# A change to a kernel

A Trainium2 kernel in Tile. Each change is traced through the code before it is run; then its result is given, and at the end why.

## The inputs

From the reference program:

~~~python
D_MODEL = 1024
BATCH = 1
SEQ = 256
DEPTH = 1
GMLP_WIDTH = D_MODEL
GMLP_GROUPS = 4
GMLP_CHUNK = 128
N_HEADS = 8
HEAD_DIM = D_MODEL // N_HEADS
ATTN_WIDTH = N_HEADS * HEAD_DIM
MOBA_BLOCK = 256
MOBA_TOPK = 3
MOBA_QCHUNK = 16
N_EXPERTS = 32
TOP_K = 4
D_EXPERT = D_MODEL
SWIGLU_LIMIT = 7.0
SWIGLU_ALPHA = 1.702
MOE_BLOCK = 256
LN_EPS = 1e-5
DEEPNORM_ALPHA = (2 * DEPTH) ** 0.25
DEEPNORM_BETA = (8 * DEPTH) ** -0.25
IN_SPLITS = (GMLP_WIDTH, GMLP_WIDTH, ATTN_WIDTH, ATTN_WIDTH, ATTN_WIDTH, D_MODEL, D_MODEL)
IN_COLS = sum(IN_SPLITS)
kernel_name = "hybrid_gmlp_moba_moe_deepnorm"
_drawn_inputs = setup_inputs
def setup_inputs(seed: int = 0) -> dict:
    key = jax.random.key(seed)
    ks = jax.random.split(key, 24)
    f32 = jnp.float32
    def nrm(k, shape, scale):
        return jax.random.normal(k, shape, f32) * scale
    D, L, E, F = D_MODEL, DEPTH, N_EXPERTS, D_EXPERT
    C, G = GMLP_CHUNK, GMLP_GROUPS
    return {
        "x": nrm(ks[0], (BATCH, SEQ, D), 1.0),
        "ln_in_g": 1.0 + nrm(ks[1], (D,), 0.02),
        "ln_in_b": nrm(ks[2], (D,), 0.02),
        "w_in": nrm(ks[3], (L, D, IN_COLS), D ** -0.5),
        "gmlp_ln_g": 1.0 + nrm(ks[4], (L, GMLP_WIDTH), 0.02),
        "gmlp_ln_b": nrm(ks[5], (L, GMLP_WIDTH), 0.02),
        "w_spatial": nrm(ks[6], (L, G, C, C), C ** -0.5),
        "b_spatial": 1.0 + nrm(ks[7], (L, G, C), 0.02),
        "w_branch_a": nrm(ks[8], (L, GMLP_WIDTH, D), GMLP_WIDTH ** -0.5),
        "w_branch_b": nrm(ks[9], (L, ATTN_WIDTH, D), ATTN_WIDTH ** -0.5),
        "w_out": nrm(ks[10], (L, D, D), DEEPNORM_BETA * D ** -0.5),
        "ln_mix_g": 1.0 + nrm(ks[11], (L, D), 0.02),
        "ln_mix_b": nrm(ks[12], (L, D), 0.02),
        "w_router": nrm(ks[13], (L, D, E), D ** -0.5),
        "b_router": nrm(ks[14], (L, E), 0.01),
        "w_up": nrm(ks[15], (L, E, D, 2 * F), D ** -0.5),
        "b_up": nrm(ks[16], (L, E, 2 * F), 0.01),
        "w_down": nrm(ks[17], (L, E, F, D), DEEPNORM_BETA * F ** -0.5),
        "b_down": nrm(ks[18], (L, E, D), 0.01),
        "ln_ffn_g": 1.0 + nrm(ks[19], (L, D), 0.02),
        "ln_ffn_b": nrm(ks[20], (L, D), 0.02),
    }
def setup_inputs(seed=0):
    import zlib
    import numpy as np
    out = dict(_drawn_inputs(seed))
    spreads = {}
    factors = {'gmlp_ln_g': 74.075,
     'gmlp_ln_b': 79.767,
     'b_spatial': 58.538,
     'b_router': 3.477,
     'b_up': 8.0,
     'b_down': 8.0,
     'ln_ffn_g': 23.04,
     'ln_ffn_b': 23.807}
    for name, (base, spread) in spreads.items():
        noise = np.random.default_rng([zlib.crc32(name.encode()), seed]).standard_normal(out[name].shape)
        drawn = base * np.exp(spread * noise) if base else spread * noise
        out[name] = __import__('jax').numpy.asarray(drawn.astype(out[name].dtype))
    for name, factor in factors.items():
        out[name] = (out[name] * factor).astype(out[name].dtype)
    return out
~~~

## The kernel

This version passes the check below. Parts that the changes do not touch are left out, as marked.

~~~python
from contextlib import ExitStack
import concourse.bass as bass
import concourse.tile as tile
from concourse import mybir
from concourse._compat import with_exitstack
FT = mybir.dt.float32
FR = mybir.dt.float32r
BF = mybir.dt.bfloat16
I32 = mybir.dt.int32
U32 = mybir.dt.uint32
AF = mybir.ActivationFunctionType
OP = mybir.AluOpType
AX = mybir.AxisListType
PSUM = bass.MemoryType.PSUM
P = 128
D = 1024
T = 2
NC = 8
H = 8
HD = 128
G = 4
NE = 32
TOPK = 4
CAP = 32
WHOLE = range(4, 30)
RESIDUAL_AT, NORM_AT = 6, 16
W1, W2, W3 = 3, 6, 4
POOL_U = (0, 1, 3)
MS = {mybir.EngineType.PE}
STARTS = {mybir.EngineType.PE, mybir.EngineType.DVE, mybir.EngineType.Activation}
SINGLE = (2, 3) + tuple(range(5, 24, 2)) + (27, 30, 31)
TRIPLE = (8, 14, 20)
N2, N3 = 15, 3
BLOCKS = [1 if p in SINGLE else 3 if p in TRIPLE else 2 for p in range(NE)]
CODES = [100, 101] + [0] * (NE - 2)
for blocks, lo in ((3, 0), (2, N3), (1, N2)):
    for i, p in enumerate([p for p in range(2, NE) if BLOCKS[p] == blocks]):
        CODES[p] = lo + i
assert sorted(CODES[2:]) == list(range(NE - 2))
GRP = 8
NOV = 32
NB = NE + NOV
EPS = 1e-5
LIMIT = 7.0
SW_ALPHA = 1.702
ALPHA = 2.0 ** 0.25
@with_exitstack
def tile_kernel(ctx: ExitStack, tc: tile.TileContext, x, ln_in_g, ln_in_b, w_in, gmlp_ln_g, gmlp_ln_b,
                w_spatial, b_spatial, w_branch_a, w_branch_b, w_out, ln_mix_g, ln_mix_b, w_router,
                b_router, w_up, b_up, w_down, b_down, ln_ffn_g, ln_ffn_b, out):
    nc = tc.nc
    keep = ctx.enter_context(tc.tile_pool(name="keep", bufs=1))
    ringp = ctx.enter_context(tc.tile_pool(name="ring", bufs=1))
    small = ctx.enter_context(tc.tile_pool(name="small", bufs=2))
    s1 = ExitStack()
    bank = {"pool": s1.enter_context(tc.tile_pool(name="psum1", bufs=1, space=PSUM)), "mm": 4, "tp": 2, "at": 2}
    def ps_mm():
        return bank["pool"].tile([P, 512], FT, name="mm", bufs=bank["mm"])
    def ps_tp():
        return bank["pool"].tile([P, 512], FT, name="tp", bufs=bank["tp"])
    def ps_at():
        return bank["pool"].tile([P, 512], FT, name="at", bufs=bank["at"])
    def bcast(src, n):
        return bass.AP(tensor=src.tensor, offset=src.offset, ap=[[0, P], [1, n]])
    x_t = x[0].rearrange("(t p) d -> p t d", p=P)
    out_t = out[0].rearrange("(t p) d -> p t d", p=P)
    R = [ringp.tile([P, 8192], FT, name=f"R{i}") for i in range(4)]
    xn = keep.tile([P, T, D], FT, name="xn")
    acc = keep.tile([P, T, D], FT, name="acc")
    for t in range(T):
        nc.sync.dma_start(xn[:, t], x_t[:, t])
    ident = keep.tile([P, P], FT, name="ident")
    nc.vector.memset(ident, 1.0)
    nc.gpsimd.affine_select(ident, ident, pattern=[[-1, P]], compare_op=OP.is_equal, fill=0.0, base=0,
                            channel_multiplier=1)
    mhalf = keep.tile([P, 1], FT, name="mhalf")
    nc.vector.memset(mhalf, -0.5)
    lnrow = keep.tile([2 * NC, P], FT, name="lnrow")
    nc.scalar.dma_start(lnrow[:NC], ln_in_g.rearrange("(c p) -> c p", p=P))
    nc.scalar.dma_start(lnrow[NC:], ln_in_b.rearrange("(c p) -> c p", p=P))
    lm = keep.tile([P, 2, NC], FT, name="lm")
    wr = keep.tile([P, NC, NE], FT, name="wr")
    rb = keep.tile([P, NE], FT, name="rb")
    bup_h = keep.tile([P, 512], FR, name="bup_h")
    bup_l = keep.tile([P, 512], FR, name="bup_l")
    def sub(r, lo, shape):
        n = shape[0] * shape[1] if len(shape) == 2 else shape[0]
        v = R[r][:, lo:lo + n]
        if len(shape) == 2:
            v = v.rearrange("p (a b) -> p a b", a=shape[0])
        return v
    piece_v = [sub(0, 0, (8, 512)), sub(0, 4096, (8, 512)), sub(1, 0, (8, 512))]
    G1 = sub(1, 4096, (T, D))
# ... lines 94 to 117 left out
    def load_piece(i):
        src = mats[i // 2][:, (i % 2) * 512:(i % 2) * 512 + 512].rearrange("(c p) n -> p c n", p=P)
        dst = piece_v[i % 3]
        if i == 0:
            for j in range(4):
                nc.sync.dma_start(dst[:, 2 * j:2 * j + 2], src[:, 2 * j:2 * j + 2])
        else:
            nc.sync.dma_start(dst, src)
# ... lines 126 to 133 left out
    order = [(p, k + h) for k, p in steps for h in "01"]
    i = order.index((2, "a0"))
    order[i:i + 4] = order[i + 2:i + 4] + order[i:i + 2]
    ring = {}
    expert_at = {0: 0, 1: 1}
    dyn = {}
    def half(slot):
        return R[slot // 2][:, slot % 2 * 4096:slot % 2 * 4096 + 4096]
    done = []
    def load_next(slot):
        done.append(slot)
        if len(ring) == len(order):
            return
        p, k = order[len(ring)]
        n = 2 if p in WHOLE else 1
        if len(done) < n:
            return
        slots = done[-n:]
        done.clear()
        for i, to in enumerate(slots):
            ring[p, k[0] + str(int(k[1]) + i)] = to
        if p not in expert_at:
            expert_at[p] = nc.values_load(dyn["ids"][0:1, p:p + 1], engines=[mybir.EngineType.SP], min_val=0,
                                          max_val=NE - 1)
        e, h = expert_at[p], int(k[1])
        if n == 2:
            assert h == 0 and slots[0] % 2 == 0 and slots[1] == slots[0] + 1
            to = R[slots[0] // 2]
        else:
            to = half(slot)
        if k[0] == "d":
            src = wd[e] if isinstance(e, int) else wd[bass.ds(e, 1)].rearrange("o p h n -> (o p) h n")
            if n == 2:
                to = to.rearrange("p (h n) -> p h n", h=2)
            else:
                src = src[:, h]
        else:
            src = wu[e] if isinstance(e, int) else wu[bass.ds(e, 1)].rearrange("o p n -> (o p) n")
            lo = 8192 * (k[0] == "b") + 4096 * h
            src = src[:, lo:lo + 4096 * n]
        if len(ring) == len(order):
            for j in range(4):
                nc.sync.dma_start(to[:, j * 1024:(j + 1) * 1024], src[:, j * 1024:(j + 1) * 1024])
        else:
            nc.sync.dma_start(to, src)
    for i in range(3):
        load_piece(i)
    sp1 = s1.enter_context(tc.tile_pool(name="s1", bufs=1))
    nc.sync.dma_start(ws_raw, w_spatial[0].rearrange("g t s -> t g s"))
    nc.sync.dma_start(bs_raw, b_spatial[0])
    nc.sync.dma_start(gmlp_gb[:, 0], bcast(gmlp_ln_g, D))
    nc.sync.dma_start(gmlp_gb[:, 1], bcast(gmlp_ln_b, D))
    nc.sync.dma_start(lnin_gb[:, 0], bcast(ln_in_g, D))
    nc.sync.dma_start(lnin_gb[:, 1], bcast(ln_in_b, D))
    nc.sync.dma_start(lm[:, 0], ln_mix_g[0].rearrange("(p c) -> p c", c=NC))
    nc.sync.dma_start(lm[:, 1], ln_mix_b[0].rearrange("(p c) -> p c", c=NC))
    nc.sync.dma_start(wr, w_router[0].rearrange("(p c) e -> p c e", c=NC))
    nc.sync.dma_start(rb, bcast(b_router[0], NE))
    nc.sync.dma_start(bup, b_up[0].rearrange("e (n f) -> (e n) f", f=512))
    mask1 = sp1.tile([P, 256], FT, name="mask1")
    nc.gpsimd.memset(mask1, 0.0)
    nc.gpsimd.affine_select(mask1, mask1, pattern=[[-1, 256]], compare_op=OP.is_ge, fill=-3.0e38, base=128,
                            channel_multiplier=1)
    hTh = sp1.tile([P, NC, 256], FR, name="hTh")
    hTl = sp1.tile([P, NC, 256], FR, name="hTl")
    yTh = sp1.tile([P, NC, 256], FR, name="yTh")
    yTl = sp1.tile([P, NC, 256], FR, name="yTl")
    def ln_stats(src):
        st = small.tile([P, 2, 6], FT, name="st")
        for j in range(2):
            nc.vector.bn_stats(st[:, j], src[:, j * 512:(j + 1) * 512])
        mv = small.tile([P, 4], FT, name="mv")
        nc.vector.bn_aggr(mv[:, 0:2], st)
        nc.vector.tensor_scalar(mv[:, 2:3], mv[:, 1:2], EPS, None, op0=OP.add)
        nc.gpsimd.tensor_tensor(mv[:, 3:4], mv[:, 2:3], mhalf, op=OP.pow)
        def finish(dst):
            nc.vector.tensor_scalar(dst, src, mv[:, 0:1], mv[:, 3:4], op0=OP.subtract, op1=OP.mult)
        return finish
    def ln_norm(src, dst):
        ln_stats(src)(dst)
    def split_psum(ps, hi, lo):
        nc.scalar.activation(hi, ps, AF.Copy)
        nc.vector.tensor_tensor(lo, ps, hi.bitcast(FT), op=OP.subtract)
    lnc = sp1.tile([P, 2, NC], FT, name="lnc")
    def first_T(j):
        ps = ps_tp() if j < 2 else ps_at()
        for t in range(T):
            for i in range(2):
                c = 2 * j + i
                o = i * 256 + t * P
                nc.tensor.transpose(ps[:, o:o + P], xn[:, t, c * P:(c + 1) * P], ident)
        for i in range(2):
            c = 2 * j + i
# ... lines 227 to 234 left out
    bsT = sp1.tile([P, G], FT, name="bsT")
    def constants():
        iota = dict(allow_small_or_imprecise_dtypes=True)
        k = {}
        k["iota_e"] = keep.tile([P, NE], FT, name="iota_e")
        nc.gpsimd.iota(k["iota_e"], pattern=[[1, NE]], base=0, channel_multiplier=0, **iota)
        k["iota_s"] = keep.tile([P, 3 * CAP], FT, name="iota_s")
        nc.gpsimd.iota(k["iota_s"], pattern=[[1, 3 * CAP]], base=1, channel_multiplier=0, **iota)
        k["ones"] = keep.tile([P, P], BF, name="ones")
        nc.vector.memset(k["ones"], 1.0)
        k["before"] = keep.tile([P, P], BF, name="before")
        nc.gpsimd.affine_select(k["before"], k["ones"], pattern=[[1, P]], compare_op=OP.is_gt, fill=0.0, base=0,
                                channel_multiplier=-1)
        k["iota_p"] = keep.tile([P, 1], FT, name="iota_p")
        nc.gpsimd.iota(k["iota_p"], pattern=[[0, 1]], base=0, channel_multiplier=1, **iota)
        k["rows"] = keep.tile([P, P], FT, name="rows_of")
        nc.gpsimd.iota(k["rows"].rearrange("p (n s) -> p n s", n=4), pattern=[[-1, 4], [0, CAP]], base=0,
                       channel_multiplier=1, **iota)
        k["onesf"] = keep.tile([2 * NE, P], FT, name="onesf")
        nc.vector.memset(k["onesf"], 1.0)
        k["rev_e"] = keep.tile([NE, NE], FT, name="rev_e")
        nc.gpsimd.iota(k["rev_e"], pattern=[[-1, NE]], base=NE - 1, channel_multiplier=0, **iota)
        k["rev_p"] = keep.tile([NE, 1], FT, name="rev_p")
        nc.gpsimd.iota(k["rev_p"], pattern=[[0, 1]], base=NE - 1, channel_multiplier=-1, **iota)
        k["ranked"] = keep.tile([NE, 1], FT, name="ranked")
        nc.vector.tensor_scalar(k["ranked"], k["iota_p"][:NE], 1.5, None, op0=OP.is_gt)
        k["fixed"] = keep.tile([NE, 1], FT, name="fixed")
        nc.vector.tensor_scalar(k["fixed"], k["iota_p"][:NE], 100.0, None, op0=OP.add)
        nc.vector.scalar_tensor_tensor(k["fixed"], k["iota_p"][:NE], 1.5, k["fixed"], op0=OP.is_lt, op1=OP.mult)
        k["code_of"] = keep.tile([NE, NE], FT, name="code_of")
        for p in range(NE):
            nc.gpsimd.memset(k["code_of"][:, p:p + 1], float(CODES[p]))
        k["slots"] = keep.tile([NE, 8], FT, name="slots")
        nc.gpsimd.iota(k["slots"], pattern=[[CAP, 8]], base=0, channel_multiplier=0, **iota)
        k["number"] = keep.tile([NE, NOV], FT, name="number")
        nc.gpsimd.iota(k["number"], pattern=[[1, NOV]], base=0, channel_multiplier=0, **iota)
        return k
    def router_prep():
        ps = ps_at()
        for c in range(NC):
            nc.tensor.matmul(ps[:, :NE], lm[:, 1, c:c + 1].to_broadcast([P, P]), wr[:, c], start=c == 0, stop=c == NC - 1)
        nc.vector.tensor_tensor(rb, ps[:, :NE], rb, op=OP.add)
        wrg = wr
        nc.vector.tensor_tensor(wrg, wr, lm[:, 0, :, None].to_broadcast([P, NC, NE]), op=OP.mult)
        return wrg
    def split_bias():
        nc.scalar.activation(bup_h, bup, AF.Copy)
        nc.gpsimd.tensor_tensor(bup_l, bup, bup_h.bitcast(FT), op=OP.subtract)
    def spatial_prep():
        ps = ps_tp()
        for g in range(G):
            nc.tensor.transpose(ps[:, g * P:(g + 1) * P], ws_raw[:, g], ident)
        nc.scalar.activation(wsT, ps.rearrange("p (g s) -> p g s", g=G), AF.Copy)
        ps = ps_tp()
        nc.tensor.transpose(ps[:, :G], bs_raw, ident[:G, :G])
        nc.vector.tensor_copy(bsT, ps[:, :G])
    def to_T(src, dh, dl, halves=(0, 1)):
        for hf in halves:
            for t in range(T):
                ps = ps_tp()
                for i in range(4):
                    c = 4 * hf + i
                    nc.tensor.transpose(ps[:, i * P:(i + 1) * P], src[:, t, c * P:(c + 1) * P], ident)
                v = ps.rearrange("p (c q) -> p c q", c=4)
                split_psum(v, dh[:, 4 * hf:4 * hf + 4, t * P:(t + 1) * P], dl[:, 4 * hf:4 * hf + 4, t * P:(t + 1) * P])
    def gmlp_norm():
        for t in range(T):
            ln_norm(va[:, t], va[:, t])
            nc.gpsimd.tensor_tensor(va[:, t], va[:, t], gmlp_gb[:, 0], op=OP.mult)
            nc.gpsimd.tensor_tensor(va[:, t], va[:, t], gmlp_gb[:, 1], op=OP.add)
    def spatial():
# ... lines 306 to 317 left out
        to_T(ua, yTh, yTl)
    def qk_T(src, dst, hf):
        for j in range(2):
            ps = ps_tp()
            for i in range(2):
                hd = 4 * hf + 2 * j + i
                for t in range(T):
                    o = i * 256 + t * P
                    nc.tensor.transpose(ps[:, o:o + P], src[:, t, hd * HD:(hd + 1) * HD], ident)
            hd = 4 * hf + 2 * j
            nc.scalar.activation(dst[:, hd:hd + 2], ps.rearrange("p (h q) -> p h q", h=2), AF.Copy)
    nmax = sp1.tile([P, 2, H], FT, name="nmax")
    ssum = sp1.tile([P, 2, H], FT, name="ssum")
    srec = sp1.tile([P, 2, H], FT, name="srec")
    SCALE = HD ** -0.5
# ... lines 333 to 381 left out
    def split(u):
        if u >= len(units):
            return
        i, j = units[u]
        w = piece_v[i % 3][:, 2 * j:2 * j + 2]
        hi = sp1.tile([P, 2, 512], FR, name="whi", bufs=3)
        lo = sp1.tile([P, 2, 512], FR, name="wlo", bufs=3)
        nc.scalar.activation(hi, w, AF.Copy)
        eng = nc.gpsimd if u in POOL_U else nc.vector
        eng.tensor_tensor(lo, w, hi.bitcast(FT), op=OP.subtract)
        wsplit[u] = (hi, lo)
    def evac(i, ps, ts=range(T)):
# ... lines 394 to 418 left out
    LOOK = 2
    def product(i, first=None):
        a_h, a_l = {"A": (yTh, yTl), "B": (yTh, yTl)}.get(names[i // 2], (hTh, hTl))
        ps = [ps_mm(), ps_mm()]
# ... lines 423 to 439 left out
        ps = ps_at()
# ... lines 441 to 451 left out
    for i in range(n_pieces):
        nm, hf = names[i // 2], i % 2
        ps = product(i) if i else ps0
        if 0 < i < n_pieces - 1:
            evac(i, ps)
        if i == n_pieces - 2:
            z_st = [small.tile([P, 2, 6], FT, name="st") for _ in range(T)]
# ... lines 459 to 478 left out
        if nm == "k":
            qk_T(k_s, kT, hf)
            if hf == 1:
                scores()
        if nm == "A" and hf == 1:
            attend()
            for slot in (4, 5, 6, 7):
                load_next(slot)
        if nm == "B":
            to_T(G1, hTh, hTl, (hf,))
        if i >= n_pieces - 3:
            for slot in ((2, 3), (0,), (1,))[i - n_pieces + 3]:
                load_next(slot)
    chain = ExitStack()
    chain.enter_context(tc.manual_schedule(engines=STARTS))
    mvs = [small.tile([P, 4], FT, name="mv") for _ in range(T)]
    def z_scale(t):
        nc.vector.tensor_scalar(mvs[t][:, 2:3], mvs[t][:, 1:2], EPS, None, op0=OP.add)
        nc.gpsimd.tensor_tensor(mvs[t][:, 3:4], mvs[t][:, 2:3], mhalf, op=OP.pow)
    evac(n_pieces - 1, ps, [0])
    nc.vector.bn_stats(z_st[0][:, 1], acc[:, 0, 512:])
    evac(n_pieces - 1, ps, [1])
    nc.vector.bn_aggr(mvs[0][:, 0:2], z_st[0])
    nc.vector.bn_stats(z_st[1][:, 1], acc[:, 1, 512:])
    z_scale(0)
    nc.vector.bn_aggr(mvs[1][:, 0:2], z_st[1])
    z_scale(1)
    s1.close()
    bank.update(pool=ctx.enter_context(tc.tile_pool(name="psum2", bufs=1, space=PSUM, reuse_waits="tile")), mm=2, tp=1,
                at=1)
    def ps_ac():
        return bank["pool"].tile([P, 1024], FT, name="ac", bufs=2)
    sp2 = ctx.enter_context(tc.tile_pool(name="s2", bufs=1, reuse_waits="tile"))
    xT = [sp2.tile([P, NC, GRP * CAP], FT, name=f"xT{i}") for i in range(2)]
    hT2 = xT[1]
    g_bc = sp2.tile([P, D], FT, name="g_bc")
    nc.sync.dma_start(g_bc, bcast(ln_mix_g[0], D))
    low, up = 0, 64
    tables = sp2.tile([P, D + T * P], FT, name="tables")
    gT = tables[:NE + 1, :T * P].rearrange("p (t q) -> p t q", t=T)
    rkT = tables[:NE, T * P:2 * T * P].rearrange("p (t q) -> p t q", t=T)
    bd = tables[up:up + NE + 1, :D]
    gD = tables[up:up + NE + 1, D:].rearrange("p (t q) -> p t q", t=T)
    gates = sp2.tile([P, T, NE + 1], FT, name="gates")
    nc.gpsimd.memset(gates[:, :, NE], ALPHA)
    iota_s, iota_p = const["iota_s"], const["iota_p"]
    def one_hot(dst, n, rank):
        nc.vector.tensor_scalar(dst, iota_s[:, :n], rank, None, op0=OP.is_equal)
    def gather(pt, dst, w, js=range(4), turns=False):
        for j in js:
            ps = (ps_at if turns and j % 2 == 0 else ps_tp)()
            for i in range(2):
                c = 2 * j + i
                for t in range(T):
                    nc.tensor.matmul(ps[:, i * w:(i + 1) * w], zn[:, t, c * P:(c + 1) * P], pt[:, t, :w],
                                     start=t == 0, stop=t == T - 1)
            for i in range(2):
                c = 2 * j + i
                if i:
                    nc.vector.tensor_scalar(dst[:, c, :w], ps[:, i * w:(i + 1) * w], lm[:, 0, c:c + 1],
                                            lm[:, 1, c:c + 1], op0=OP.mult, op1=OP.add)
                else:
                    nc.scalar.activation(dst[:, c, :w], ps[:, i * w:(i + 1) * w], AF.Identity,
                                         scale=lm[:, 0, c:c + 1], bias=lm[:, 1, c:c + 1])
    def weighted(rank, gate, k):
        ptg = sp2.tile([P, T, P], FT, name="ptg", bufs=4)
        for t in range(T):
            nc.vector.tensor_scalar(ptg[:, t].rearrange("p (n s) -> p n s", n=4),
                                    iota_s[:, None, k * CAP:(k + 1) * CAP].to_broadcast([P, 4, CAP]), rank(t), gate(t),
                                    op0=OP.is_equal, op1=OP.mult)
        return ptg
    def spread(ptg):
        ps = ps_tp()
        for t in range(T):
            nc.tensor.transpose(ps[:, t * P:(t + 1) * P], ptg[:, t], ident)
        qt = sp2.tile([P, T, P], FT, name="qt", bufs=4)
        nc.vector.tensor_copy(qt, ps[:, :T * P].rearrange("p (t q) -> p t q", t=T))
        return qt
    def bias_rows(e4):
        at = sp2.tile([P, P], FR, name="rows", bufs=3)
        nc.vector.tensor_scalar(at, const["rows"], e4, None, op0=OP.is_equal)
        return at
    def up_bias(ps, at):
        nc.tensor.matmul(ps, at, bup_h, start=True, stop=False)
        nc.tensor.matmul(ps, at, bup_l, start=False, stop=False)
    def up_quad(ps, w, xs, c):
        for n in range(4):
            o = c % 2 * 2048 + n * 512
            nc.tensor.matmul(ps[n * CAP:(n + 1) * CAP], xs[:, c], w[:, o:o + 512], start=False, stop=c == NC - 1)
    def swiglu(ps):
        act = sp2.tile([2 * CAP, 512], FT, name="act", bufs=4)
        gg = sp2.tile([2 * CAP, 512], FT, name="gg", bufs=2)
        sg = sp2.tile([2 * CAP, 512], FT, name="sg", bufs=2)
        nc.vector.tensor_scalar(gg, ps[:2 * CAP], LIMIT, None, op0=OP.min)
        nc.scalar.activation(sg, gg, AF.Sigmoid, scale=SW_ALPHA)
        nc.vector.tensor_scalar(act, ps[2 * CAP:], LIMIT, -LIMIT, op0=OP.min, op1=OP.max)
        nc.gpsimd.tensor_tensor(gg, gg, sg, op=OP.mult)
        nc.vector.scalar_tensor_tensor(act, act, 1.0, gg, op0=OP.add, op1=OP.mult)
        return act
    def act_T(act):
        ps = ps_tp()
        v = act.rearrange("p (q c) -> p c q", c=4)
        for c in range(4):
            nc.tensor.transpose(ps[:, c * 2 * CAP:(c + 1) * 2 * CAP], v[:, c], ident[:2 * CAP, :2 * CAP])
        at = sp2.tile([P, 4, 2, CAP], FT, name="actT", bufs=4)
        nc.vector.tensor_copy(at, ps[:, :8 * CAP].rearrange("p (c h s) -> p c h s", c=4, h=2))
        return at
    def down_half(py, at, w, h, tick=None):
        for c in range(4):
            for n in range(4):
                o = c * D + n * 256
                nc.tensor.matmul(py[n * CAP:(n + 1) * CAP, :256], at[:, c, h], w[:, o:o + 256],
                                 start=h == 0 and c == 0, stop=h == 1 and c == 3)
            if tick and c % 2:
                tick()
    def y_of(py):
        y = sp2.tile([P, 256], FT, name="y", bufs=3)
        nc.scalar.activation(y, py[:, :256], AF.Copy)
        return y
    def scatter(y, qt, to, start, stop):
        for t in range(T):
            for n in range(4):
                s = slice(n * CAP, (n + 1) * CAP)
                nc.tensor.matmul(to[n // 2][:, n % 2, t * 256:(t + 1) * 256], qt[s, t], y[s],
                                 start=start and t == 0, stop=stop and t == T - 1)
    tab = sp2.tile([P, 2 * T + 1, NB], FT, name="tab")
    ids = sp2.tile([P, NB], I32, name="ids")
    left = sp2.tile([P, 1], I32, name="left")
    e4 = sp2.tile([P, NE], FT, name="e4")
    fours = sp2.tile([P, 2], FT, name="fours")
    nc.gpsimd.iota(fours, pattern=[[4, 2]], base=0, channel_multiplier=0, allow_small_or_imprecise_dtypes=True)
    dyn["ids"] = ids
    cm = sp2.tile([NE, 16], FT, name="cm")
    keys = sp2.tile([NE, NE], FT, name="keys")
    perm = sp2.tile([NE, NB], FT, name="perm")
    shift = sp2.tile([NE, NB], FT, name="shift")
    nc.vector.memset(shift[:, :NE], 0.0)
    def place_counts():
        ps = ps_at()
# ... lines 618 to 633 left out
        nc.vector.tensor_scalar(cap, cap, float(CAP), None, op0=OP.mult)
# ... lines 635 to 637 left out
        nb = sp2.tile([NE, 1], BF, name="nb")
        nc.vector.tensor_copy(nb, nl)
        return nb
    def place_left(nb):
        ps = ps_at()
        nc.tensor.matmul(ps[:NE, 0:1], before[:NE, :NE], nb, start=True, stop=True)
        nc.tensor.matmul(ps[:, 1:2], ones[:NE], nb, start=True, stop=True)
        cap, nl, lo, hi, at = (cm[:, i:i + 1] for i in (3, 5, 6, 7, 4))
        nc.vector.tensor_copy(left, ps[:, 1:2])
        nc.vector.tensor_copy(lo, ps[:NE, 0:1])
        nc.vector.tensor_tensor(hi, lo, nl, op=OP.add)
        num, pl, sh = const["number"], perm[:, NE:], shift[:, NE:]
        nc.vector.tensor_scalar(pl, num, hi, None, op0=OP.is_lt)
        nc.vector.scalar_tensor_tensor(pl, num, lo, pl, op0=OP.is_ge, op1=OP.mult)
        nc.vector.scalar_tensor_tensor(at, lo, -float(CAP), cap, op0=OP.mult, op1=OP.add)
        nc.vector.tensor_scalar(sh, num, float(CAP), at, op0=OP.mult, op1=OP.add)
        nc.vector.scalar_tensor_tensor(sh, sh, -1.0, pl, op0=OP.mult, op1=OP.mult)
    def turn_tables():
        ps = ps_tp()
        for t in range(T):
            nc.tensor.transpose(ps[:NE + 1, t * P:(t + 1) * P], gates[:, t], ident)
            nc.tensor.transpose(ps[:NE, (T + t) * P:(T + t + 1) * P], rk[:, t], ident)
        pd = ps_at()
        for t in range(T):
            nc.tensor.matmul(pd[up:up + NE + 1, t * P:(t + 1) * P], gates[:, t], ident, start=True, stop=True)
        nc.scalar.activation(gD, pd[up:up + NE + 1, :T * P].rearrange("p (t q) -> p t q", t=T), AF.Copy)
        nc.scalar.activation(gT, ps[:NE + 1, :T * P].rearrange("p (t q) -> p t q", t=T), AF.Copy)
        nc.scalar.activation(rkT, ps[:NE, T * P:2 * T * P].rearrange("p (t q) -> p t q", t=T), AF.Copy)
    def place_table():
        ps = ps_at()
        for t in range(T):
            nc.tensor.matmul(ps[:, t * NB:(t + 1) * NB], rkT[:, t], perm, start=True, stop=False)
            nc.tensor.matmul(ps[:, t * NB:(t + 1) * NB], const["onesf"][:NE], shift, start=False, stop=True)
            nc.tensor.matmul(ps[:, (T + t) * NB:(T + t + 1) * NB], gT[:NE, t], perm, start=True, stop=True)
        nc.tensor.matmul(ps[:, 2 * T * NB:(2 * T + 1) * NB], iota_p[:NE].to_broadcast([NE, P]), perm, start=True,
                         stop=True)
        nc.vector.tensor_copy(tab, ps[:, :(2 * T + 1) * NB].rearrange("p (a b) -> p a b", b=NB))
        nc.vector.tensor_copy(ids, tab[:, 2 * T])
        nc.vector.tensor_scalar(e4, tab[:, 2 * T, :NE], 4.0, None, op0=OP.mult)
    def residual():
        nc.scalar.activation(g_bc, g_bc, AF.Copy, scale=ALPHA)
        for t in range(T):
            nc.gpsimd.tensor_tensor(acc[:, t].rearrange("p (q c) -> p q c", c=NC),
                                    zn[:, t].rearrange("p (c q) -> p q c", c=NC),
                                    g_bc.rearrange("p (q c) -> p q c", c=NC), op=OP.mult)
    def add_residual(t, n):
        to = yacc[n // 2][:, n % 2, t * 256:(t + 1) * 256]
        nc.tensor.matmul(to, gD[:, t], bd[:, n * 256:(n + 1) * 256], start=False, stop=False)
        nc.tensor.matmul(to, ident, acc[:, t, n * 256:(n + 1) * 256], start=False, stop=False)
    gb = acc
    def last_norm(a, j):
        ps = ps_tp()
        nc.tensor.matmul(ps, const["onesf"][32 * a:32 * a + 1], g_bc[32 * a:32 * a + 1, j * 512:(j + 1) * 512],
                         start=True, stop=True)
        nc.scalar.activation(gb[:, a, j * 512:(j + 1) * 512], ps, AF.Copy)
    groups = [[0, 1], [2]]
    for p in range(3, NE):
        if len(groups) == 2 or sum(BLOCKS[q] for q in groups[-1]) + BLOCKS[p] > GRP:
            groups.append([])
        groups[-1].append(p)
    group_of = {p: g for g, ps in enumerate(groups) for p in ps}
    at_col = {p: CAP * sum(BLOCKS[q] for q in ps if q < p) for ps in groups for p in ps}
    width = [CAP * sum(BLOCKS[q] for q in ps) for ps in groups]
    pts = {}
    def col(p, t, what):
        if p < 2:
            return (rk, gates)[what][:, t, p:p + 1]
        return tab[:, what * T + t, p:p + 1]
    def masks(g):
        pts[g] = sp2.tile([P, T, GRP * CAP], FT, name="pt", bufs=2)
        for p in groups[g]:
            for t in range(T):
                n = BLOCKS[p] * CAP
                one_hot(pts[g][:, t, at_col[p]:at_col[p] + n], n, col(p, t, 0))
    def gather_group(g, js=range(4)):
        if g not in pts:
            masks(g)
        gather(pts[g], xT[g % 2], width[g], js, g == 0)
    clock = [0]
    pend = []
    def tick():
        clock[0] += 1
        if pend and pend[0][0] <= clock[0]:
            pend.pop(0)[1]()
    def later(wait, f):
        pend.append((clock[0] + wait, f))
    ups, acts, actTs, qts = {}, {}, {}, {}
    def xs_of(u):
        p, k = u
        o = at_col[p] + k * CAP
        return xT[group_of[p] % 2][:, :, o:o + CAP]
    rows = {}
    def start_up(u, other=False):
        p = u[0]
        if p not in rows:
            rows[p] = bias_rows((fours if p < 2 else e4)[:, p:p + 1])
        ups[u] = (ps_at if other else ps_mm)()
        up_bias(ups[u], rows[p])
    def up_part(us, i):
        w = half(ring[us[0][0], ("a0", "a1", "b0", "b1")[i]])
        for u in us:
            for c in (2 * i, 2 * i + 1):
                up_quad(ups[u], w, xs_of(u), c)
                tick()
    def turn(u):
        actTs[u] = act_T(acts.pop(u))
    def end_up(u):
        acts[u] = swiglu(ups.pop(u))
        later(5, lambda: turn(u))
    LAST = (NE - 1, BLOCKS[NE - 1] - 1)
    def weigh(u):
        p, k = u
        qts[u] = spread(weighted(lambda t: col(p, t, 0), lambda t: col(p, t, 1), k))
    def step(kind, p, free):
        blocks = [(p, k) for k in range(BLOCKS[p])]
        if kind == "a":
            for u in blocks:
                if u not in ups:
                    start_up(u, u[1] == 2)
            for i in range(2):
                up_part(blocks, i)
                free(p, ("a0", "a1")[i])
        elif kind == "b":
            up_part(blocks, 2)
            free(p, "b0")
            for u in blocks:
                up_part([u], 3)
                end_up(u)
            free(p, "b1")
            for u in blocks:
                later(1, lambda u=u: weigh(u))
        else:
            for u in blocks:
                while u not in qts or u not in actTs:
                    pend.pop(0)[1]()
            for u in blocks:
                py = ps_at()
                for h in range(2):
                    down_half(py, actTs[u], half(ring[p, f"d{h}"]), h, tick)
                    if u == blocks[-1]:
                        free(p, f"d{h}")
                y = y_of(py)
                later(2, lambda u=u, y=y: scatter(y, qts.pop(u), yacc, u == (0, 0), False))
    maskb = sp2.tile([P, T, NE], BF, name="maskb")
    rk = sp2.tile([P, T, NE], FT, name="rk")
    zn = xn
    def warm(n, ps):
        for _ in range(n):
            nc.tensor.matmul(ps.rearrange("p (a q) -> p a q", a=4), ones, ones[:, None, :].to_broadcast([P, 4, P]),
                             start=True, stop=True)
    def turn_z(t, wide):
        halves = [(ps_at if t else ps_tp)(), wide[:, t * 512:(t + 1) * 512]]
        for j in range(2):
            for i in range(4):
                c = 4 * j + i
                nc.tensor.transpose(halves[j][:, i * P:(i + 1) * P], zn[:, t, c * P:(c + 1) * P], ident)
            dst = hT2[:, 4 * j:4 * j + 4, t * P:(t + 1) * P]
            src = halves[j].rearrange("p (c q) -> p c q", c=4)
            if j and t:
                nc.vector.tensor_copy(dst, src)
            else:
                nc.scalar.activation(dst, src, AF.Copy)
    def pick(t, ps):
        for c in range(NC):
            nc.tensor.matmul(ps[:, :NE], hT2[:, c, t * P:(t + 1) * P], wrg[:, c], start=c == 0, stop=c == NC - 1)
        lg = sp2.tile([P, NE], FT, name="lg", bufs=2)
        nc.vector.tensor_tensor(lg, ps[:, :NE], rb, op=OP.add)
        v8 = sp2.tile([P, 8], FT, name="v8", bufs=2)
        nc.vector.max(v8, lg)
        i8 = sp2.tile([P, 8], U32, name="i8", bufs=2)
        nc.vector.max_index(i8, v8, lg)
        i4 = sp2.tile([P, TOPK], FT, name="i4", bufs=2)
        nc.vector.tensor_copy(i4, i8[:, :TOPK])
        eq = sp2.tile([P, NE, TOPK], FT, name="eq", bufs=1)
        nc.vector.tensor_tensor(eq, const["iota_e"][:, :, None].to_broadcast([P, NE, TOPK]),
                                i4[:, None, :].to_broadcast([P, NE, TOPK]), op=OP.is_equal)
        with nc.allow_low_precision(reason="zeros and ones"):
            nc.vector.tensor_reduce(maskb[:, t], eq, axis=AX.X, op=OP.add)
        return ps, lg, v8
    start_up((0, 0))
    for t in range(T):
        nc.vector.tensor_scalar(zn[:, t].rearrange("p (c q) -> p q c", c=NC),
                                acc[:, t].rearrange("p (q c) -> p q c", c=NC), mvs[t][:, 0:1], mvs[t][:, 3:4],
                                op0=OP.subtract, op1=OP.mult)
    spare = ps_ac()
    warm(W1, spare[:, :512])
    for t in range(T):
        turn_z(t, spare)
    both = ps_ac()
    picks = [pick(t, both[:, t * 512:(t + 1) * 512]) for t in range(T)]
    nc.sync.dma_start(bd[:NE], b_down[0])
    nc.sync.dma_start(bd[NE:], ln_mix_b)
    idle = ps_ac()[:, :512]
    warm(W2, idle)
    for t in range(T):
        ps = picks[t][0][:, NE:2 * NE]
        nc.tensor.matmul(ps, before, maskb[:, t], start=True, stop=t == 0)
        if t:
            nc.tensor.matmul(ps, ones, maskb[:, 0], start=False, stop=True)
        nc.vector.scalar_tensor_tensor(rk[:, t], ps, 1.0, maskb[:, t], op0=OP.add, op1=OP.mult)
    warm(W3, idle)
    gather_group(0, range(2))
    for t in range(T):
        _, lg, v8 = picks[t]
        nv = sp2.tile([P, 4], FT, name="nv", bufs=2)
        nc.vector.tensor_scalar(nv[:, 0:1], v8[:, 0:1], -1.0, None, op0=OP.mult)
        ex = sp2.tile([P, NE], FT, name="ex", bufs=1)
# ... lines 845 to 851 left out
    nb = place_counts()
    up_part(first[1:], 0)
    for u in first:
        up_part([u], 1)
    gather_group(0, range(2, 4))
    chain.close()
    residual()
    yacc = [ps_ac().rearrange("p (n q) -> p n q", n=2) for _ in range(2)]
    j_of = {g: list(range(4)) if g else [] for g in range(len(groups))}
    with tc.manual_schedule(engines=MS):
        def free(p, k):
            load_next(ring[p, k])
        def fetch(g):
            if g < len(groups):
                masks(g)
                for j in range(4):
                    later(1, lambda: gather_group(g, [j_of[g].pop(0)]))
        free(0, "a0")
        free(0, "a1")
        nc.sync.dma_start(g_bc[0:1], ln_ffn_g)
        nc.sync.dma_start(g_bc[32:33], ln_ffn_b)
        later(1, lambda: place_left(nb))
        later(2, turn_tables)
        later(6, place_table)
        for kind, p in steps[1:-1]:
            while kind == "a" and j_of[group_of[p]]:
                pend.pop(0)[1]()
            step(kind, p, free)
            if kind == "b":
                if p == 0:
                    while place_table in [f for _, f in pend]:
                        pend.pop(0)[1]()
                    fetch(1)
                g = group_of[p]
                if p == groups[g][-1]:
                    fetch(g + 2)
                if p == RESIDUAL_AT:
                    for t in range(T):
                        for n in range(4):
                            later(1, lambda t=t, n=n: add_residual(t, n))
                if p == NORM_AT:
                    for a in range(2):
                        for j in range(2):
                            later(1, lambda a=a, j=j: last_norm(a, j))
        while pend:
            pend.pop(0)[1]()
    n_left = nc.values_load(left[0:1, 0:1], min_val=0, max_val=NOV)
    with tc.For_i(0, n_left) as i:
        cur = sp2.tile([P, 2 * T + 1, 1], FT, name="cur")
        nc.vector.tensor_copy(cur, tab[:, :, bass.ds(i + NE, 1)])
        idx = sp2.tile([P, 1], I32, name="idx")
        nc.vector.tensor_copy(idx, cur[:, 2 * T])
        e = nc.values_load(idx[0:1, 0:1], engines=[mybir.EngineType.SP], min_val=0, max_val=NE - 1)
        up_e = wu[bass.ds(e, 1)].rearrange("o p n -> (o p) n")
        ra, rbb, rd = [R[r] for r in range(4) if r != ring[LAST[0], "d0"] // 2]
        nc.sync.dma_start(ra, up_e[:, 0:8192])
        nc.sync.dma_start(rbb, up_e[:, 8192:16384])
        nc.sync.dma_start(rd.rearrange("p (h n) -> p h n", h=2), wd[bass.ds(e, 1)].rearrange("o p h n -> (o p) h n"))
        four = sp2.tile([P, 1], FT, name="four")
        nc.vector.tensor_scalar(four, cur[:, 2 * T], 4.0, None, op0=OP.mult)
        pt = sp2.tile([P, T, CAP], FT, name="ptl")
        for t in range(T):
            one_hot(pt[:, t], CAP, cur[:, t])
        xs = xT[(len(groups) - 1) % 2][:, :, :CAP]
        gather(pt, xs, CAP)
        ps = ps_mm()
        up_bias(ps, bias_rows(four))
        for c in range(NC):
            up_quad(ps, (ra if c < 4 else rbb)[:, c // 2 % 2 * 4096:], xs, c)
        at = act_T(swiglu(ps))
        qt = spread(weighted(lambda t: cur[:, t], lambda t: cur[:, T + t], 0))
        py = ps_at()
        for h in range(2):
            down_half(py, at, rd[:, h * 4096:], h)
        scatter(y_of(py), qt, yacc, False, False)
    f_st = sp2.tile([P, T, 4, 6], FT, name="f_st")
    f_mv = sp2.tile([P, T, 4], FT, name="f_mv")
    def half_stats(t, j):
        for n in range(2):
            nc.vector.bn_stats(f_st[:, t, 2 * j + n], yacc[j][:, n, t * 256:(t + 1) * 256])
    def row_stats(t):
        m = f_mv[:, t]
        nc.vector.bn_aggr(m[:, 0:2], f_st[:, t])
        nc.vector.tensor_scalar(m[:, 2:3], m[:, 1:2], EPS, None, op0=OP.add)
        nc.gpsimd.tensor_tensor(m[:, 3:4], m[:, 2:3], mhalf, op=OP.pow)
    def stats():
        for t in range(T):
            for j in range(2):
                half_stats(t, j)
            row_stats(t)
    with tc.manual_schedule(engines=STARTS):
        py = ps_at()
# ... lines 944 to 960 left out
_INS = ['x', 'ln_in_g', 'ln_in_b', 'w_in', 'gmlp_ln_g', 'gmlp_ln_b', 'w_spatial', 'b_spatial', 'w_branch_a',
        'w_branch_b', 'w_out', 'ln_mix_g', 'ln_mix_b', 'w_router', 'b_router', 'w_up', 'b_up', 'w_down', 'b_down',
        'ln_ffn_g', 'ln_ffn_b']
_OUTS = [((1, 256, 1024), 'float32')]
def kernel(**inputs):
# ... lines 966 to 972 left out
    for name in _INS:
        a = _np.ascontiguousarray(inputs[name])
        arrays[f"in_{name}_dram"] = a
        args.append(nc.dram_tensor(f"in_{name}_dram", a.shape, _mybir.dt.from_np(a.dtype), kind="ExternalInput").ap())
    for i, (shape, dtype) in enumerate(_OUTS):
        dt = _mybir.dt.from_np(_np.dtype(dtype))
        args.append(nc.dram_tensor(f"out_{i}_dram", shape, dt, kind="ExternalOutput").ap())
# ... lines 980 to 985 left out
~~~

## The check

Each version is built for the chip and then run in the instruction-level simulator with its race detector on. The run must end, and the outputs must be finite and agree with the reference within bounds. A version can fail by a data race, a semaphore race, a deadlock, NaN or inf, wrong values, a read of memory that it has not written, or a refusal by the build. The simulator fills memory that was never written with NaN and refuses most reads of bytes that still belong to an earlier tile. Tile gives a tile its slot at its first write; tiles of one tag take their slots in the order in which the code first writes them, while other ready work may be reordered; a deadlock over slots is found when the kernel is built. The race detector takes semaphore waits and drains, with what follows from them, as order. Queue order serves between TensorE's matmuls and transposes, except in the row-tile case below; on another engine it does not order a compute instruction's write after an earlier compute instruction's read, whatever the distance. It also counts as data races, when nothing orders them, two engines on one PSUM bank and 32-partition quadrant, reads included; two matmuls from different row tiles of one tiling mode into one bank and quadrant; and two Pool instructions in which different Q7 cores both read or both write the same 16 partitions, the cores being counted from each operand's start partition. A wait on an engine's compute instruction covers its earlier compute instructions. Most reads of SBUF or PSUM bytes last written under another tensor's name are refused, padding included.

## Change 1, to the kernel above

~~~diff
--- before.py
+++ after.py
@@ -23,7 +23,7 @@
 TOPK = 4
 CAP = 32
 WHOLE = range(4, 30)
-RESIDUAL_AT, NORM_AT = 6, 16
+RESIDUAL_AT, NORM_AT = (5, 11), 16
 W1, W2, W3 = 3, 6, 4
 POOL_U = (0, 1, 3)
 MS = {mybir.EngineType.PE}
@@ -37,7 +37,7 @@
     for i, p in enumerate([p for p in range(2, NE) if BLOCKS[p] == blocks]):
         CODES[p] = lo + i
 assert sorted(CODES[2:]) == list(range(NE - 2))
-GRP = 8
+GRP = 4
 NOV = 32
 NB = NE + NOV
 EPS = 1e-5
@@ -66,7 +66,6 @@
     out_t = out[0].rearrange("(t p) d -> p t d", p=P)
     R = [ringp.tile([P, 8192], FT, name=f"R{i}") for i in range(4)]
     xn = keep.tile([P, T, D], FT, name="xn")
-    acc = keep.tile([P, T, D], FT, name="acc")
     for t in range(T):
         nc.sync.dma_start(xn[:, t], x_t[:, t])
     ident = keep.tile([P, P], FT, name="ident")
@@ -190,6 +189,7 @@
     nc.sync.dma_start(wr, w_router[0].rearrange("(p c) e -> p c e", c=NC))
     nc.sync.dma_start(rb, bcast(b_router[0], NE))
     nc.sync.dma_start(bup, b_up[0].rearrange("e (n f) -> (e n) f", f=512))
+    acc = sp1.tile([P, T, D], FT, name="acc")
     mask1 = sp1.tile([P, 256], FT, name="mask1")
     nc.gpsimd.memset(mask1, 0.0)
     nc.gpsimd.affine_select(mask1, mask1, pattern=[[-1, 256]], compare_op=OP.is_ge, fill=-3.0e38, base=128,
@@ -503,16 +503,22 @@
     z_scale(0)
     nc.vector.bn_aggr(mvs[1][:, 0:2], z_st[1])
     z_scale(1)
+    zn = xn
+    for t in range(T):
+        nc.vector.tensor_scalar(zn[:, t].rearrange("p (c q) -> p q c", c=NC),
+                                acc[:, t].rearrange("p (q c) -> p q c", c=NC), mvs[t][:, 0:1], mvs[t][:, 3:4],
+                                op0=OP.subtract, op1=OP.mult)
     s1.close()
     bank.update(pool=ctx.enter_context(tc.tile_pool(name="psum2", bufs=1, space=PSUM, reuse_waits="tile")), mm=2, tp=1,
                 at=1)
     def ps_ac():
         return bank["pool"].tile([P, 1024], FT, name="ac", bufs=2)
     sp2 = ctx.enter_context(tc.tile_pool(name="s2", bufs=1, reuse_waits="tile"))
-    xT = [sp2.tile([P, NC, GRP * CAP], FT, name=f"xT{i}") for i in range(2)]
-    hT2 = xT[1]
-    g_bc = sp2.tile([P, D], FT, name="g_bc")
-    nc.sync.dma_start(g_bc, bcast(ln_mix_g[0], D))
+    R.append(sp2.tile([P, 8192], FT, name="R4"))
+    load_next(8)
+    load_next(9)
+    hT2 = sp2.tile([P, NC, 2 * GRP * CAP], FT, name="hT2")
+    xT = [hT2.rearrange("p (g a) q -> p g (a q)", g=2)[:, i].rearrange("p (c q) -> p c q", c=NC) for i in range(2)]
     low, up = 0, 64
     tables = sp2.tile([P, D + T * P], FT, name="tables")
     gT = tables[:NE + 1, :T * P].rearrange("p (t q) -> p t q", t=T)
@@ -541,7 +547,7 @@
                     nc.scalar.activation(dst[:, c, :w], ps[:, i * w:(i + 1) * w], AF.Identity,
                                          scale=lm[:, 0, c:c + 1], bias=lm[:, 1, c:c + 1])
     def weighted(rank, gate, k):
-        ptg = sp2.tile([P, T, P], FT, name="ptg", bufs=4)
+        ptg = sp2.tile([P, T, P], FT, name="ptg", bufs=2)
         for t in range(T):
             nc.vector.tensor_scalar(ptg[:, t].rearrange("p (n s) -> p n s", n=4),
                                     iota_s[:, None, k * CAP:(k + 1) * CAP].to_broadcast([P, 4, CAP]), rank(t), gate(t),
@@ -555,7 +561,7 @@
         nc.vector.tensor_copy(qt, ps[:, :T * P].rearrange("p (t q) -> p t q", t=T))
         return qt
     def bias_rows(e4):
-        at = sp2.tile([P, P], FR, name="rows", bufs=3)
+        at = sp2.tile([P, P], FR, name="rows", bufs=2)
         nc.vector.tensor_scalar(at, const["rows"], e4, None, op0=OP.is_equal)
         return at
     def up_bias(ps, at):
@@ -566,9 +572,9 @@
             o = c % 2 * 2048 + n * 512
             nc.tensor.matmul(ps[n * CAP:(n + 1) * CAP], xs[:, c], w[:, o:o + 512], start=False, stop=c == NC - 1)
     def swiglu(ps):
-        act = sp2.tile([2 * CAP, 512], FT, name="act", bufs=4)
+        act = sp2.tile([2 * CAP, 512], FT, name="act", bufs=3)
         gg = sp2.tile([2 * CAP, 512], FT, name="gg", bufs=2)
-        sg = sp2.tile([2 * CAP, 512], FT, name="sg", bufs=2)
+        sg = sp2.tile([2 * CAP, 512], FT, name="sg", bufs=1)
         nc.vector.tensor_scalar(gg, ps[:2 * CAP], LIMIT, None, op0=OP.min)
         nc.scalar.activation(sg, gg, AF.Sigmoid, scale=SW_ALPHA)
         nc.vector.tensor_scalar(act, ps[2 * CAP:], LIMIT, -LIMIT, op0=OP.min, op1=OP.max)
@@ -674,25 +680,38 @@
         nc.vector.tensor_copy(tab, ps[:, :(2 * T + 1) * NB].rearrange("p (a b) -> p a b", b=NB))
         nc.vector.tensor_copy(ids, tab[:, 2 * T])
         nc.vector.tensor_scalar(e4, tab[:, 2 * T, :NE], 4.0, None, op0=OP.mult)
-    def residual():
-        nc.scalar.activation(g_bc, g_bc, AF.Copy, scale=ALPHA)
-        for t in range(T):
-            nc.gpsimd.tensor_tensor(acc[:, t].rearrange("p (q c) -> p q c", c=NC),
-                                    zn[:, t].rearrange("p (c q) -> p q c", c=NC),
-                                    g_bc.rearrange("p (q c) -> p q c", c=NC), op=OP.mult)
-    def add_residual(t, n):
-        to = yacc[n // 2][:, n % 2, t * 256:(t + 1) * 256]
-        nc.tensor.matmul(to, gD[:, t], bd[:, n * 256:(n + 1) * 256], start=False, stop=False)
-        nc.tensor.matmul(to, ident, acc[:, t, n * 256:(n + 1) * 256], start=False, stop=False)
-    gb = acc
+    def load_row(at, src):
+        nc.sync.dma_start(tables[at:at + 1, :D], src)
+    def spread_row(at, j):
+        ps = ps_tp()
+        nc.tensor.matmul(ps, const["onesf"][at:at + 1], tables[at:at + 1, j * 512:(j + 1) * 512], start=True, stop=True)
+        return ps
+    def residual(j):
+        ps = spread_row(0, j)
+        def part(t, todo):
+            ys = []
+            for i in range(2):
+                y = sp2.tile([P, 256], FT, name="y", bufs=3)
+                z = zn[:, t].rearrange("p (c q) -> p q c", c=NC)[:, 64 * j + 32 * i:64 * j + 32 * i + 32]
+                nc.vector.scalar_tensor_tensor(y.rearrange("p (q c) -> p q c", c=NC), z, ALPHA,
+                                               ps[:, i * 256:(i + 1) * 256].rearrange("p (q c) -> p q c", c=NC),
+                                               op0=OP.mult, op1=OP.mult)
+                ys.append(y)
+            def add():
+                for i in range(2):
+                    n = 2 * j + i
+                    to = yacc[j][:, i, t * 256:(t + 1) * 256]
+                    nc.tensor.matmul(to, gD[:, t], bd[:, n * 256:(n + 1) * 256], start=False, stop=False)
+                    nc.tensor.matmul(to, ident, ys[i], start=False, stop=False)
+            later(2, add)
+            if todo:
+                later(2, lambda: part(todo[0], todo[1:]))
+        part(0, [1])
     def last_norm(a, j):
-        ps = ps_tp()
-        nc.tensor.matmul(ps, const["onesf"][32 * a:32 * a + 1], g_bc[32 * a:32 * a + 1, j * 512:(j + 1) * 512],
-                         start=True, stop=True)
-        nc.scalar.activation(gb[:, a, j * 512:(j + 1) * 512], ps, AF.Copy)
-    groups = [[0, 1], [2]]
-    for p in range(3, NE):
-        if len(groups) == 2 or sum(BLOCKS[q] for q in groups[-1]) + BLOCKS[p] > GRP:
+        nc.scalar.activation(gb[:, a, j * 512:(j + 1) * 512], spread_row((32, 0)[a], j), AF.Copy)
+    groups = [[0, 1]]
+    for p in range(2, NE):
+        if p == 2 or sum(BLOCKS[q] for q in groups[-1]) + BLOCKS[p] > GRP:
             groups.append([])
         groups[-1].append(p)
     group_of = {p: g for g, ps in enumerate(groups) for p in ps}
@@ -780,7 +799,6 @@
                 later(2, lambda u=u, y=y: scatter(y, qts.pop(u), yacc, u == (0, 0), False))
     maskb = sp2.tile([P, T, NE], BF, name="maskb")
     rk = sp2.tile([P, T, NE], FT, name="rk")
-    zn = xn
     def warm(n, ps):
         for _ in range(n):
             nc.tensor.matmul(ps.rearrange("p (a q) -> p a q", a=4), ones, ones[:, None, :].to_broadcast([P, 4, P]),
@@ -815,10 +833,6 @@
             nc.vector.tensor_reduce(maskb[:, t], eq, axis=AX.X, op=OP.add)
         return ps, lg, v8
     start_up((0, 0))
-    for t in range(T):
-        nc.vector.tensor_scalar(zn[:, t].rearrange("p (c q) -> p q c", c=NC),
-                                acc[:, t].rearrange("p (q c) -> p q c", c=NC), mvs[t][:, 0:1], mvs[t][:, 3:4],
-                                op0=OP.subtract, op1=OP.mult)
     spare = ps_ac()
     warm(W1, spare[:, :512])
     for t in range(T):
@@ -855,11 +869,13 @@
         up_part([u], 1)
     gather_group(0, range(2, 4))
     chain.close()
-    residual()
     yacc = [ps_ac().rearrange("p (n q) -> p n q", n=2) for _ in range(2)]
     j_of = {g: list(range(4)) if g else [] for g in range(len(groups))}
     with tc.manual_schedule(engines=MS):
         def free(p, k):
+            if len(ring) < len(order) and order[len(ring)][0] > 1:
+                while place_table in [f for _, f in pend]:
+                    pend.pop(0)[1]()
             load_next(ring[p, k])
         def fetch(g):
             if g < len(groups):
@@ -868,8 +884,6 @@
                     later(1, lambda: gather_group(g, [j_of[g].pop(0)]))
         free(0, "a0")
         free(0, "a1")
-        nc.sync.dma_start(g_bc[0:1], ln_ffn_g)
-        nc.sync.dma_start(g_bc[32:33], ln_ffn_b)
         later(1, lambda: place_left(nb))
         later(2, turn_tables)
         later(6, place_table)
@@ -879,17 +893,18 @@
             step(kind, p, free)
             if kind == "b":
                 if p == 0:
-                    while place_table in [f for _, f in pend]:
-                        pend.pop(0)[1]()
+                    load_row(0, ln_mix_g)
+                    load_row(32, ln_ffn_g)
                     fetch(1)
                 g = group_of[p]
                 if p == groups[g][-1]:
                     fetch(g + 2)
-                if p == RESIDUAL_AT:
-                    for t in range(T):
-                        for n in range(4):
-                            later(1, lambda t=t, n=n: add_residual(t, n))
+                if p in RESIDUAL_AT:
+                    later(1, lambda p=p: residual(RESIDUAL_AT.index(p)))
                 if p == NORM_AT:
+                    load_row(0, ln_ffn_b)
+                if p == NE - 2:
+                    gb = R[ring[p, "b0"] // 2][:, :2 * D].rearrange("p (a d) -> p a d", a=2)
                     for a in range(2):
                         for j in range(2):
                             later(1, lambda a=a, j=j: last_norm(a, j))
@@ -903,7 +918,7 @@
         nc.vector.tensor_copy(idx, cur[:, 2 * T])
         e = nc.values_load(idx[0:1, 0:1], engines=[mybir.EngineType.SP], min_val=0, max_val=NE - 1)
         up_e = wu[bass.ds(e, 1)].rearrange("o p n -> (o p) n")
-        ra, rbb, rd = [R[r] for r in range(4) if r != ring[LAST[0], "d0"] // 2]
+        ra, rbb, rd = [R[ring[k] // 2] for k in ((NE - 1, "a0"), (NE - 1, "b0"), (NE - 2, "d0"))]
         nc.sync.dma_start(ra, up_e[:, 0:8192])
         nc.sync.dma_start(rbb, up_e[:, 8192:16384])
         nc.sync.dma_start(rd.rearrange("p (h n) -> p h n", h=2), wd[bass.ds(e, 1)].rearrange("o p h n -> (o p) h n"))
~~~

### Trace

1. The hunks, in order.
   - `RESIDUAL_AT` becomes (5, 11). `GRP` goes 8 to 4, so a group has at most 128 columns.
   - `acc` moves from `keep` to `sp1`, and the two `zn` ops move ahead of `s1.close()`.
   - `R4` joins the ring from `sp2`, with `load_next(8)` and `load_next(9)`. `xT` becomes two views of `hT2`. `g_bc` goes.
   - Bufs: `ptg` 4→2, `rows` 3→2, `act` 4→3, `sg` 2→1.
   - Residual and norm rows go through `tables[0]` and `tables[32]`, using tags `tp` and `y`.
   - Groups are rebuilt; `free` may drain `pend`; `gb` becomes a ring tile; the tail loop picks its ring tiles by `ring`.

2. `acc` and `zn`. The last shown reads of `acc` are the two `zn` ops, now before `s1.close()`, with `mvs` already set by `z_scale`. The write `load_next(8)` makes into R4 may reuse `sp1` bytes; the `sp2` pool was opened with `reuse_waits="tile"`, so it waits for the old tiles. No shown line names `acc` or `g_bc` later. Lines 94-117 and 944-960 are left out.

3. Ring order. `steps` is left out. The swap at `(2, "a0")`, with the old need that no id be read before `place_table`, fits the pair order 0a 0b 1a 0d 1b 1d 2a 2b 3a 2d 3b 4a ... Initial slots are 4,5 / 6,7 / 2,3 / 0,1, then 8,9 take 1b. `free(0,"a0")` and `free(0,"a1")` put 1d in 4,5. `free(0,"b0")` finds `len(ring)` = 12 and `order[12]` = (2,"a0"), which needs `ids`. Is `ids` written? The new loop in `free` pops `place_table` first, so it is.

4. Parity for `WHOLE`. Frees come as even then odd slot of one tile, so the assert on `slots` holds, slots 8 and 9 included.

5. End of the ring. From pair index 7 the tiles cycle R1, R0, R4, R3, R2. 30b is index 91 (R2), 31a 92 (R1), 31b 93 (R0), 30d 94 (R4), 31d 95 (R3). `ra`, `rbb`, `rd` are R1, R0, R4. These avoid `gb` in R2 and the last down weights in R3. `free(30,"b0")` is use 91 and there is no load 96, so `load_next` returns and R2 is not overwritten. `gb` is set before the lambdas run; the closure sees it.

6. Groups. [0,1], [2,3,4], [5,6,7], [8,9], [10,11], [12,13], ... [30,31]: 15 groups, widths at most 128. `hT2` [P,8,256] becomes [P,2,1024], each half viewed as [P,8,128]: right shape. `gather_group(0)` now overwrites the first half of `hT2`, which `pick` reads; `pick` is earlier in the code and on the same tile, so that write is held by a tracked dependency. `fetch(g+2)` runs after the last `b` of group g, so xT[g%2] is free. The tail takes xT[14%2] = xT[0], also finished.

7. `tables` rows. `load_row(0, ln_mix_g)` overwrites row 0 of `gT` and `rkT`; row 32 holds `gT`'s ALPHA row. Does a reader remain? Only `place_table`, drained in step 3 before the `if p == 0` lines. `bd` and `gD` live at partitions 64 to 96. `ln_ffn_b` enters row 0 after `b` of 16; `residual(1)` read it soon after 11. `last_norm` reads 32 for the gain and 0 for the bias: right.

8. Residual arithmetic. `z` covers q from 64j+32i, 32 values by 8 c, which are columns 512j+256i of the output; `n` = 2j+i agrees. The DVE op has one PSUM input, as allowed. ALPHA multiplies z·g, and the bias part still comes through the ALPHA gate and `bd` row 32.

9. Slots, `tp` (bufs 1) and `y` (bufs 3). PE is in code order. `residual` holds its `tp` tile until `part(1, [])`; would a `tp` write between stop PE before the add that frees `y`?
   - p = 5: pending at the end of `b` (clock T): turn T+5, weigh, residual. Step a6 has 8 ticks: turn at 5, weigh at 6, residual at 7. d5 ticks: add at 9, second part at 10, second add at 12. No `tp` is written between 7 and 10. The fourth `y` waits for the first, whose add is earlier on PE.
   - p = 11: turn 5, weigh 6, gathers 7 to 10, residual 11. Then `y_of` for block 11 takes the third slot, in b12 add at 13, second part at 14, scatter 15, second add 16. No `tp` is written between; the new `y` tiles reuse slots that the add at 13 freed.
   The cycle does not form.

10. Smaller bufs. `act`: for p below 31, all of p−1's turns are forced before `d` of p−1, which precedes `b` of p, so three suffice for a triple. `ptg` is freed by the transposes right after it. `sg` at 1 only serializes ScalarE and Pool. `rows` at 2: p's rows are done after its `up_bias`, before p+1 starts.

11. Space, per partition. Shown `keep` 17152, `small` 192, ring 131072. Shown `sp2`: R4 32768, hT2 8192, tables 5120, gates 288, ptg 2048, qt 4096, rows 1024, act 6144, gg 4096, sg 2048, actT 4096, y 3072; the table and placement tiles about 2464; pt and router tiles 3584; tail tiles about 576. That is about 79616, in all about 228032. The Trainium skill gives 224 KiB active, 229376, and about 208 KiB after descriptor scratch. The version before sums the same way to about 224416, above 208 KiB already, so the builder's limit here is higher. At most about 1.3 KiB remain under 224 KiB for hidden tiles. The sum cannot be completed; no refusal follows from shown lines.

12. Matmul legality. `spread_row` contracts K=1 at partition 0 or 32 for both operands and writes one 512-column bank. `add` uses `gD` and `bd` at 64, K=33, as before, and `ident` with `ys[i]` at 0, all fp32. Reuse of the sole `tp` bank waits on its readers, so row tiles do not overlap there.

13. Weighing. No certain fault was found. The riskiest new access is the held `tp` tile with three `y` slots, closed by `later(2, add)` queued ahead of the second part with no `tp` write between. Second is the `gb` tile in R2, closed by the ring arithmetic. What remains is the thin space margin and hidden tail lines. The forecast is a pass.

Verdict before the run: it passes the check (chance of passing: 75 in 100).

### Result

The version passed the check. It also gave the right result on a Trainium2 chip.

## Why change 1 passed

A near version read memory that it had not written, or went out of bounds:

~~~text
RuntimeError: Attempt to read data for sbuf tensor ids_1952 (id: 221) accessed memory that's potentially conflicting with
  - whi_1838 (line 387, id: 206)
~~~

From that version to this one:

~~~diff
--- before.py
+++ after.py
@@ -874,4 +874,7 @@
     with tc.manual_schedule(engines=MS):
         def free(p, k):
+            if len(ring) < len(order) and order[len(ring)][0] > 1:
+                while place_table in [f for _, f in pend]:
+                    pend.pop(0)[1]()
             load_next(ring[p, k])
         def fetch(g):
@@ -891,6 +894,4 @@
             if kind == "b":
                 if p == 0:
-                    while place_table in [f for _, f in pend]:
-                        pend.pop(0)[1]()
                     load_row(0, ln_mix_g)
                     load_row(32, ln_ffn_g)
~~~

The change adds `R4`, and with it `load_next(8)` and `load_next(9)`, so the ring runs two slots further ahead. Ten halves are placed before the steps, and `free(0, "a0")` and `free(0, "a1")` make twelve. Taking the pair order that the swap at `(2, "a0")` implies, the free of `"b0"` inside `step("b", 0)` then reaches (2, "a0"), the first load whose expert number comes from `values_load(dyn["ids"]...)`.

`ids` is written only by `place_table`, queued with `later(6, place_table)`. Just four ticks of `up_part(blocks, 2)` have passed in that step, so `place_table` is still pending. The new `while place_table in [f for _, f in pend]` in `free` pops it before `load_next`.

The near version drained only under `if p == 0`, after `step` had returned. Its message names the result: `ids_1952` was read while its bytes could still be those of `whi_1838`, an `sp1` tile, because nothing had yet been written to `ids`. With eight initial halves the kernel before the change reached this load one pair of frees later, after that drain.

The deciding rule is the check's, stated there and shown by the message: most reads of a tile's bytes before they are written under its name are refused. The version passed in the simulator and gave the right result on the chip.

The trace in hindsight. The forecast was right. Step 3 decided it: twelve loaded halves, (2,"a0") next, and the drain in `free` ahead of the read. Step 13 nevertheless ranked the held `tp` tile and `gb` as the riskiest, not this read. Step 11's "about 224416" recounts to 224448 with the same padding (228032 less 3584); no conclusion changes. The ring cycle, the 15 groups and the tick counts recount as written. Steps 3 and 5 rested on the left-out `steps`; the near version's message agrees with the order in step 3. Step 2's hidden `acc` readers and step 11's incomplete sum are settled for this build by the pass.

To carry over. When a prefetch ring gains slots, recount which queued free now issues the first load with a run-time index, and check that the writer of that index is traced before that free and not merely before the end of the step.
